# A change to a kernel

A Trainium2 kernel in raw Bass. Each change is traced through the code before it is run; then its result is given, and at the end why.

## The inputs

From the reference program:

~~~python
D_MODEL = 1024
BATCH = 1
SEQ = 512
DEPTH = 2
HEAD_DIM = 64
RET_HEADS = 4
RET_DK = 64
RET_DV = 128
DIL_HEADS = 4
SB_HEADS = 4
MIX_WIDTH = RET_HEADS * RET_DV + DIL_HEADS * HEAD_DIM + SB_HEADS * HEAD_DIM
IN_SIZES = (RET_HEADS * RET_DK, RET_HEADS * RET_DK, RET_HEADS * RET_DV, RET_HEADS * RET_DV,
            DIL_HEADS * HEAD_DIM, DIL_HEADS * HEAD_DIM, DIL_HEADS * HEAD_DIM,
            SB_HEADS * HEAD_DIM, SB_HEADS * HEAD_DIM, SB_HEADS * HEAD_DIM)
IN_WIDTH = sum(IN_SIZES)
D_FF = 2816
BLOCK = 128
RET_CHUNK = 128
WINDOWS = (128, 512, 2048)
DILATIONS = (1, 4, 16)
ROPE_THETA = 10000.0
ALPHA = (2.0 * DEPTH) ** 0.25
BETA = (8.0 * DEPTH) ** -0.25
LN_EPS = 1e-5
GN_EPS = 1e-6
FFN_RES = 0.5
N_MOD = 9
ROT_DIM = HEAD_DIM // 4
ROPE_THETA_2 = 500000.0
A_HEADS = (D_MODEL // 2) // (2 * HEAD_DIM)
B_HEADS = (D_MODEL // 2) // HEAD_DIM
KV_LORA = D_MODEL // 4
IDX_HEADS = 4
IDX_DIM = 64
TOPK_MAX = 256
QBLOCK = 128
C_WIDTH = D_MODEL // 2
CONV_W = 3
def setup_inputs(seed=0):
    out = dict(first_inputs(seed))
    for name, value in second_inputs(seed + 1).items():
        if name != "x":
            out[name + "_2"] = value
    return out
def setup_inputs(seed=0):
    import zlib
    import numpy as np
    out = dict(_drawn_inputs(seed))
    spreads = {}
    factors = {'g_xattn_2': 8.0,
     'g_mem_2': 5.845,
     'gq_x_2': 8.0,
     'gk_x_2': 8.0,
     'lam_q1_2': 6.734,
     'lam_q2_2': 6.533,
     'g_kv_b_2': 5.274,
     'gq_b_2': 8.0,
     'gk_b_2': 8.0,
     'g_kidx_2': 3.614,
     'pool_scale_2': 3.533}
    for name, (base, spread) in spreads.items():
        noise = np.random.default_rng([zlib.crc32(name.encode()), seed]).standard_normal(out[name].shape)
        drawn = base * np.exp(spread * noise) if base else spread * noise
        out[name] = __import__('jax').numpy.asarray(drawn.astype(out[name].dtype))
    for name, factor in factors.items():
        out[name] = (out[name] * factor).astype(out[name].dtype)
    return out
~~~

## The kernel

This version passes the check below. Parts that the changes do not touch are left out, as marked.

~~~python
from contextlib import ExitStack
import numpy as np
import concourse.bass as bass
from concourse import mybir
F32 = mybir.dt.float32
F32R = mybir.dt.float32r
I32 = mybir.dt.int32
ALU = mybir.AluOpType
ACT = mybir.ActivationFunctionType
AXX = mybir.AxisListType.X
P = 128
S = 512
D = 1024
NT = D // P
ALPHA = 4.0 ** 0.25
NEG = -1e30
TAKEN = -3e38
# ... lines 18 to 25 left out
VEC = {}
def _vec_layout():
    at = 0
# ... lines 29 to 46 left out
class Queue:
    def __init__(self, key, eng, sems):
        self.key, self.eng, self.sems = key, eng, sems
        self.n, self.seen = 0, {}
    def __call__(self, waits, fn, sig=True, sem=None):
        need = []
        for k, v in flat(waits):
# ... lines 54 to 56 left out
        if sig and sem is None:
            self.n += 1
        if self.eng is not None:
# ... lines 60 to 62 left out
            if sem is not None:
                ins.then_inc(self.sems[sem], 16)
            elif sig:
                ins.then_inc(self.sems[self.key], 1)
        return (self.key, self.n)
class Slot:
    def __init__(self, ap):
        self.ap, self.w, self.busy = ap, [], False
    def done(self, *tokens):
        self.w = list(tokens)
        self.busy = False
# ... lines 74 to 79 stand in the diff
            s = self.slots[i]
            self.i += 1
            if not s.busy and i < (first or len(self.slots)):
                break
        assert not s.busy
        s.busy = True
        return s
class Prog:
    def __init__(self, nc, dram, out, plan, mem, tag):
        self.nc, self.dram, self.out, self.plan, self.tag = nc, dram, out, plan, tag
        live = plan is not None
# ... lines 91 to 98 left out
        self.HH = mem["HH"]
        self.HL = mem["HL"]
# ... lines 101 to 117 left out
        self.COS2 = mem["COS2"]
        self.SIN2 = mem["SIN2"]
        self.c1 = mem["c1"]
        self.c2 = mem["c2"]
# ... lines 122 to 124 left out
        self.ident = mem["ident"]
# ... lines 126 to 128 left out
        self.perm2 = mem["perm2"]
        self.causal = mem["causal"]
        self.strict = mem["strict"]
        self.blk = mem["blk"]
        self.col1024 = mem["col1024"]
        self.col256 = mem["col256"]
        self.col128 = mem["col128"]
        self.inv = mem["inv"]
        self.nalloc = 0
        self.order = []
        self.banks = Ring([b[:, :] for b in self.psum[0:6]])
        self.held = Ring([b[:, :] for b in self.psum[6:8]])
        self.tmp = Ring([self.TMP[:, i, :] for i in range(self.TMP.shape[1])])
        self.small = Ring([self.SM[:, i, :] for i in range(self.SM.shape[1])])
        self.newt = Slot(None)
        self.yr = Ring([self.NY[:, i, :] for i in range(2)])
        self.ndma = {}
        self.taken = 0
        self.nload = 0
        self.nsplit = 0
        self.stage_w = {}
        self.landed = {}
        self.split_of = {}
        self.wslot = [[], []]
        self.nw = 0
        self.base = []
        self.fill = []
# ... lines 156 to 162 stand in the diff
    def more_tmp(self, ctx, n):
        t = self.alloc(ctx, "xt", [P, n, S])
        new = [Slot(t[:, i, :]) for i in range(n)]
        for x in new:
            x.w = self.base
        self.tmp.slots.extend(new)
        return new
    def less_tmp(self, new):
        assert not any(x.busy for x in new)
        self.tmp.slots = [x for x in self.tmp.slots if x not in new]
    def barrier(self):
        self.base = [(q.key, q.n) for q in (self.pe, self.act, self.dve, self.pool) if q.n]
    def load(self, key, dst, src, waits=()):
        n = self.ndma.get(key, 0) + 1
        self.ndma[key] = n
        self.sp(list(waits), lambda e: e.dma_start(dst, src), sem=key)
        return (key, 16 * n)
    def issue(self, j):
        if j >= len(self.plan):
            return
        name, idx, raw = self.plan[j]
# ... lines 184 to 188 left out
    def split(self, j):
        name, idx, raw = self.plan[j]
# ... lines 191 to 194 left out
        free = self.wslot[ws]
        th = self.act([self.landed[j], free], lambda e: e.activation(wh, src, ACT.Copy))
        cut = n * 5 // 8
        t1 = self.pool([self.landed[j], th, free], lambda e: e.tensor_tensor(
            wl[:, 0:cut], src[:, 0:cut], wh[:, 0:cut].bitcast(F32), ALU.subtract))
        t2 = self.dve([self.landed[j], th, free], lambda e: e.tensor_tensor(
# ... lines 201 to 204 left out
    def take(self, name, idx, raw=False):
# ... lines 206 to 217 left out
        done = 0
# ... lines 219 to 232 left out
        wh, wl, toks, ws = self.split_of[j]
        self.ada_step()
        return j, wh, wl, toks, ws
    def release(self, ch, token):
        if self.ada_sum:
            self.ada_sum()
            self.ada_sum = None
        if self.plan is not None:
            self.wslot[ch[-1]] = [token]
# ... lines 242 to 245 left out
    def mm(self, waits, out, lhsT, rhs, start=True, stop=True, sig=False):
        return self.pe(waits, lambda e: e.matmul(out, lhsT, rhs, start=start, stop=stop,
                                                 skip_group_check=True), sig=sig)
    def mm3(self, waits, out, ah, al, bh, bl, start, stop, sig=False):
        self.mm(waits, out, ah, bh, start, False)
        self.mm([], out, ah, bl, False, False)
        return self.mm([], out, al, bh, False, stop, sig)
    def feat(self, ch, kt, nc_, t, X, xt, N=S, M=P, off=None):
        _, wh, wl, toks, _ = ch
        whv = wh[:, 0:kt * nc_].rearrange("p (k n) -> p k n", k=kt)
        wlv = wl[:, 0:kt * nc_].rearrange("p (k n) -> p k n", k=kt)
        a = t * P if off is None else off
        b = self.banks.get()
        for k in range(kt):
            tok = self.mm3([toks, xt[k], b.w], b.ap[0:M, 0:N], whv[:, k, a:a + M], wlv[:, k, a:a + M],
                           X[0][:, k, 0:N], X[1][:, k, 0:N], k == 0, k == kt - 1, sig=(k == kt - 1))
            if k % 4 == 3:
                self.tick()
        return b, tok
    def feat2(self, ch, kt, X, xt, eager=False, N=S):
        if not eager:
            for t in range(2):
                yield self.feat(ch, kt, 256, t, X, xt, N)
            return
        _, wh, wl, toks, _ = ch
        whv = wh[:, 0:kt * 256].rearrange("p (k n) -> p k n", k=kt)
        wlv = wl[:, 0:kt * 256].rearrange("p (k n) -> p k n", k=kt)
        bs = [self.banks.get(), self.banks.get()]
        tok = [None, None]
        for k in range(kt):
            for t in range(2):
                tok[t] = self.mm3([toks, xt[k], bs[t].w], bs[t].ap[:, 0:N], whv[:, k, t * P:(t + 1) * P],
                                  wlv[:, k, t * P:(t + 1) * P], X[0][:, k, 0:N], X[1][:, k, 0:N],
                                  k == 0, k == kt - 1, sig=(k == kt - 1))
            if k % 2 == 1:
                self.tick()
        yield bs[0], tok[0]
        yield bs[1], tok[1]
    def toks(self, ch, kt, nc_, tiles, X, xt, cols=None, n=None, view=None):
        _, wh, wl, toks, _ = ch
        whv = wh[:, 0:kt * nc_].rearrange("p (k n) -> p k n", k=kt)
        wlv = wl[:, 0:kt * nc_].rearrange("p (k n) -> p k n", k=kt)
        c0, n = (0, nc_) if cols is None else cols
        b = self.banks.get()
        for q, i in enumerate(tiles):
            for k in range(kt):
                tok = self.mm3([toks, xt[k], b.w], b.ap[:, q * n:(q + 1) * n],
                               X[0][:, k, i * P:(i + 1) * P], X[1][:, k, i * P:(i + 1) * P],
                               whv[:, k, c0:c0 + n], wlv[:, k, c0:c0 + n],
                               k == 0, k == kt - 1, sig=(k == kt - 1 and i == tiles[-1]))
            if n == 256:
                self.tick()
        return b, tok
    def parts(self, hi, lo, src, waits, lo_on=None, free=()):
        th = self.act([waits, list(free)], lambda e: e.activation(hi, src, ACT.Copy))
        q = lo_on or self.pool
        tl = q([waits, th, list(free)], lambda e: e.tensor_tensor(lo, src, hi.bitcast(F32), ALU.subtract))
        return [th, tl]
    def stat(self, b, col, step, src, tok, rhs, start, stop, n=1, tiles=4):
        for i in range(tiles):
            t = self.mm([tok, b.w], b.ap[:, i * step + col:i * step + col + n], src[:, i * P:(i + 1) * P],
                        rhs, start if i == 0 else False, stop, sig=(i == tiles - 1))
        return t
    def rsqrt(self, src, n, eps, waits):
        y = self.yr.get()
        d, v, u, a, g, yy = self.dve, self.NV[:, 0:n], self.NU[:, 0:n], self.NA[:, 0:n], self.NG[:, 0:n], y.ap[:, 0:n]
        t = d([waits, (d.key, d.n)], lambda e: e.tensor_scalar(v, src, eps, None, ALU.add))
        read = t
        t = d([t], lambda e: e.tensor_scalar(u, v.bitcast(I32), 1, None, ALU.logical_shift_right))
        t = d([t, y.w], lambda e: e.tensor_scalar(yy.bitcast(I32), u, -1.0, float(0x5F3759DF), ALU.mult, ALU.add))
        for _ in range(3):
            t = d([t], lambda e: e.tensor_tensor(a, yy, yy, ALU.mult))
            t = d([t], lambda e: e.scalar_tensor_tensor(g, a, -0.5, v, ALU.mult, ALU.mult))
            t = d([t], lambda e: e.scalar_tensor_tensor(yy, g, 1.5, yy, ALU.add, ALU.mult))
        return y, t, read
    def spread(self, y, cols, tok, ring=None, tiles=4):
        b = (ring or self.banks).get()
        for i in range(tiles):
            c = cols[i]
            t = self.mm([tok, b.w], b.ap[:, i * P:(i + 1) * P], y[:, c:c + 1].to_broadcast([P, P]),
                        self.ident, sig=(i == tiles - 1))
        return b, t
# ... lines 328 to 331 left out
        ch = self.take("w_ada", l * 36 + c, raw=True)
# ... lines 333 to 336 left out
        ts, last = self.ada_rows(w, c, acc, ch[2])
# ... lines 338 to 354 left out
        ts = self.dve(t, lambda e: e.tensor_tensor(a0, a0, a1, ALU.add))
# ... lines 356 to 369 left out
        at = l * 72 + 2 * c
        dst, bias = self.MOD[:, at:at + 2 * n], self.vec("b_ada", at, 2 * n)
        tm = self.dve([tok, self.vec_t], lambda e: e.tensor_tensor(dst, b.ap[:, 0:2 * n], bias, ALU.add))
# ... lines 373 to 410 left out
    def vec(self, name, i=0, n=1):
        at = VEC[name][0] + i
        return self.VEC[:, at:at + n]
# ... lines 414 to 421 left out
        self.ht = self.to_h(lambda n: [t, tsh, self.x_t[n]], s.ap, sh)
# ... lines 423 to 427 left out
        ht, prev = [], None
# ... lines 429 to 444 left out
        g, tg = self.mod(l, which)
# ... lines 446 to 476 left out
        rd, sq = [], []
# ... lines 478 to 496 left out
        y, t, read = self.rsqrt(var.ap[:, 0:4], 4, 1e-5, [tv])
# ... lines 498 to 500 left out
        last = []
# ... lines 502 to 521 left out
        tv = None
# ... lines 523 to 530 left out
        sq[n][1] = eng([t, u], lambda e: e.tensor_tensor(q.ap, q.ap, r.ap, ALU.add))
# ... lines 532 to 537 left out
        st = self.held.get()
        tv = self.stat(st, 0, 1, acc.ap, ta, self.col1024, True, True)
        acc.done(tv)
        y, t, read = self.rsqrt(st.ap[:, 0:4], 4, 1e-6, [tv])
# ... lines 542 to 544 left out
        b, tb = self.spread(y.ap, range(4), t)
        y.done(tb)
        self.ht = []
# ... lines 548 to 556 left out
    def ffn(self, kind, names, l, groups, update, mean):
        H = (self.HH, self.HL)
        self.barrier()
        base = self.base
        sums = Slot(None)
        with ExitStack() as ctx:
# ... lines 563 to 565 left out
            for gi, (g0, G) in enumerate(groups):
                AH, AL = A[gi % 2]
                at = []
                for m in range(G // 2):
                    idx = l * up_n + g0 // 2 + m
                    if kind == "swiglu":
# ... lines 572 to 580 left out
                        for t in range(2):
                            b, tok = self.feat(ch, 8, 256, t, H, self.ht)
                            q, ts = sl[t]
                            ta = self.dve([tok, ts], lambda e, q=q, b=b: e.tensor_tensor(q.ap, q.ap, b.ap, ALU.mult))
# ... lines 585 to 589 left out
                    else:
                        ch = self.take(names["up"], idx)
                        for t, (b, tok) in enumerate(self.feat2(ch, 8, H, self.ht, gi == 0 and m == 0)):
# ... lines 593 to 595 left out
                            ta = self.dve([ts], lambda e, q=q: e.tensor_tensor(q.ap, q.ap, q.ap, ALU.mult))
# ... lines 597 to 616 left out
        self.barrier()
# ... lines 618 to 642 left out
    def project_out(self, name, idx0, kt, nc_, Y, yt, update, mean):
        sums, done = Slot(None), []
        per = nc_ // P
        for c in range(NT // per):
# ... lines 647 to 652 left out
            if mean:
                last = c == NT // per - 1
# ... lines 655 to 657 left out
        self.hfree = [tok]
        return sums
    def copy_out(self, dst, b, tok, waits=(), scale=None, q=None, src=None):
        src = b.ap if src is None else src
        q = q or self.act
        if q is self.act:
            if scale is None:
                t = q([tok, list(waits)], lambda e: e.activation(dst, src, ACT.Copy))
            else:
                t = q([tok, list(waits)], lambda e: e.activation(dst, src, ACT.Copy, scale=scale))
        else:
            t = q([tok, list(waits)], lambda e: e.tensor_copy(dst, src))
        return t
    def rope(self, x, tok, perm, cos, sin, ctok=()):
        b = self.banks.get()
        tp = self.mm([tok, b.w, list(ctok)], b.ap, perm, x, sig=True)
        q = self.tmp.get()
        t1 = self.dve([tp, q.w, list(ctok)], lambda e: e.tensor_tensor(q.ap, b.ap, sin, ALU.mult))
        b.done(t1)
        t2 = self.pool([tok, tp, list(ctok)], lambda e: e.tensor_tensor(x, x, cos, ALU.mult))
        t3 = self.dve([t1, t2], lambda e: e.tensor_tensor(x, x, q.ap, ALU.add))
# ... lines 679 to 691 stand in the diff
            self.tick()
    def softmax_rows(self, src, n, bias, tok, extra=(), mask_from=None):
        q, sm = self.tmp.get(), self.small.get()
        e_, mx, nm, sm_, rc = q.ap[:, 0:n], sm.ap[:, 0:1], sm.ap[:, 1:2], sm.ap[:, 2:3], sm.ap[:, 3:4]
        if bias is not None:
            t = self.dve([tok, q.w, sm.w, list(extra)], lambda e: e.tensor_tensor_reduce(
                e_, src.ap[:, 0:n], bias, 1.0, -3e38, ALU.add, ALU.max, mx))
            src.done(t)
            t = self.dve([t], lambda e: e.tensor_scalar(nm, mx, -1.0, None, ALU.mult))
            t = self.act([t], lambda e: e.activation(e_, e_, ACT.Exp, bias=nm, accum_out=sm_))
        else:
# ... lines 703 to 707 left out
    def attend(self, Q, K, V, lo, i, n, bias, extra, out, osl, first, last, finish):
        b = self.banks.get()
        tok = self.mm([extra, b.w], b.ap[:, 0:n], Q, K, sig=True)
# ... lines 711 to 718 left out
        for j in range(n // P):
            tt = self.pe([t, b.w], lambda e, j=j: e.transpose(b.ap[:, j * P:(j + 1) * P], e_[:, j * P:(j + 1) * P], self.ident),
                         sig=(j == n // P - 1))
# ... lines 722 to 727 left out
        for j in range(n // P):
            to = self.mm([t, o.w, extra], osl(o), V(j), p.ap[:, j * P:(j + 1) * P], j == 0, j == n // P - 1,
                         sig=(j == n // P - 1))
# ... lines 731 to 733 left out
def consts():
# ... lines 735 to 753 left out
    blk = np.zeros((P, 2), f)
# ... lines 755 to 760 left out
    col = np.zeros((P, 1), f)
# ... lines 762 to 778 left out
    sel = np.zeros((P, 13 * P), f)
    for v in range(13 * P):
        sel[v // 64, v] = 1.0
    ct = np.zeros((P, 64), f)
    for g, wd in enumerate((2, 4, 8, 16)):
        ct[:, g * 16:(g + 1) * 16] = 1.0 / np.minimum(np.arange(16) + 1, wd)
    c2 = {"sel": sel, "count": ct}
    out = []
    for d in (cc, c1, c2):
        at, where = 0, {}
# ... lines 789 to 793 left out
def first_mixer(p, l):
    H = (p.HH, p.HL)
    p.barrier()
    base = p.base
    with ExitStack() as ctx:
# ... lines 799 to 804 left out
        yt = [None] * 8
# ... lines 806 to 808 left out
        def fproj(idx, dst, key, scale=None, eager=False, after=None):
            ch = p.take("w_in", l * 12 + idx)
            r = []
            for t, (b, tok) in enumerate(p.feat2(ch, 8, H, p.ht, eager)):
                r.append(p.copy_out(dst[:, t, :], b, tok, base, scale))
                b.done(r[-1])
            p.release(ch, tok)
            tk[key] = r
# ... lines 817 to 828 left out
        def keep(n, o, to, dst, waits=()):
            t = p.copy_out(dst, o, to, waits)
# ... lines 831 to 903 left out
        def ret_norm():
# ... lines 905 to 907 left out
            for h in range(4):
                dst, t = oh[h]
                tm = p.stat(st, h, 4, dst, t, p.col128, True, True)
# ... lines 911 to 914 left out
            st = p.held.get()
            prev = None
            for h in range(5):
                if h < 4:
                    dst, to = oh[h]
                    b, tb = p.spread(y.ap, [4 * i + h for i in range(4)], t)
                    td = p.dve([tb, to], lambda e: e.tensor_tensor(dst, dst, b.ap, ALU.subtract))
# ... lines 922 to 925 left out
                if prev is not None:
                    q0, ts0 = prev
                    tv = p.stat(st, h - 1, 4, q0.ap, ts0, p.col128, True, True)
                    q0.done(tv)
                prev = (q, ts)
                yield
            y.done(tb)
            y, t, read = p.rsqrt(st.ap[:, 0:16], 16, 1e-6, [tv])
            st.done(read)
            yield
            for h in range(4):
                dst, to = oh[h]
                b, tb = p.spread(y.ap, [4 * i + h for i in range(4)], t)
                g = RG[:, h, :]
                tg = p.pool([tk["rg"][h], to], lambda e: e.tensor_tensor(g, dst, g, ALU.mult))
                td = p.dve([tb, tg], lambda e: e.tensor_tensor(g, g, b.ap, ALU.mult))
# ... lines 942 to 951 left out
        def dil_units():
            for pr in range(2):
# ... lines 954 to 958 left out
                for i in range(4):
                    for c in range(2):
                        n = (i + 1) * P
                        r = slice(64 * c, 64 * c + 64)
                        yield p.attend(
# ... lines 964 to 967 left out
                            lambda o, to, pr=pr: keep(4 + pr, o, to, DQ[:, pr, :]))
# ... lines 969 to 987 left out
        fproj(6, DQ, "dq", 0.125)
        fproj(7, DK, "dk")
        roped(DQ, "dq", "dil")
        roped(DK, "dk", "dil")
        last = tproj(8, DV, 0, "dv")
        p.hfree = [last]
        p.pipeline(dil_units())
        for i, n in enumerate((6, 7, 0, 1, 2, 3, 4, 5)):
            src, t = kept[n]
            yt[n] = p.parts(p.HH[:, n, :], p.HL[:, n, :], src, [t], (p.pool, p.dve)[i % 2], p.hfree)
        s, ts = p.gate(l, 5, 1.0)
        r = p.project_out("w_out", l * 4, 8, 256, H, yt, lambda n, b, tok: p.update_gated(n, b, tok, s, ts), "ln")
        s.done(p.x_t[7])
# ... lines 1001 to 1014 stand in the diff
    base = p.base
    with ExitStack() as ctx:
        QA, KA, VA = (p.alloc(ctx, n, [P, 4, S]) for n in ("qa", "ka", "va"))
        QB, KB, VB = (p.alloc(ctx, n, [P, 4, S]) for n in ("qb", "kb", "vb"))
        QI, KI = p.alloc(ctx, "qi", [P, 2, S]), p.alloc(ctx, "ki", [P, S])
# ... lines 1020 to 1172 stand in the diff
            n = (i + 1) * P
            sub = []
            for c in range(2):
                r = slice(64 * c, 64 * c + 64)
                b = p.banks.get()
                tok = p.mm([qa[h], ka[h], b.w], b.ap[:, 0:n], QA[r, h, i * P:(i + 1) * P], KA[r, h, 0:n], sig=True)
                sub.append(p.softmax_rows(b, n, p.causal[:, 384 - i * P:S], tok))
            yield
            (q0, s0, t0), (q1, s1, t1) = sub
            e0, e1 = q0.ap[:, 0:n], q1.ap[:, 0:n]
            t0 = p.dve([t0], lambda e: e.reciprocal(s0.ap[:, 3:4], s0.ap[:, 2:3]))
            t1 = p.dve([t1], lambda e: e.reciprocal(s1.ap[:, 3:4], s1.ap[:, 2:3]))
            t0 = p.dve([t0], lambda e: e.tensor_scalar(e0, e0, s0.ap[:, 3:4], None, ALU.mult))
            t1 = p.dve([t1, p.lam_t], lambda e: e.tensor_tensor(s1.ap[:, 4:5], s1.ap[:, 3:4], lam, ALU.mult))
# ... lines 1187 to 1192 left out
            for j in range(i + 1):
                tt = p.pe([t, b.w], lambda e, j=j: e.transpose(b.ap[:, j * P:(j + 1) * P], e0[:, j * P:(j + 1) * P], p.ident),
                          sig=(j == i))
            q0.done(tt)
            pt = p.tmp.get()
            t = p.act([tt, pt.w], lambda e: e.activation(pt.ap[:, 0:n], b.ap[:, 0:n], ACT.Copy))
            b.done(t)
            yield
            if not cell:
                cell.append(p.held.get())
            o = cell[0]
            for j in range(i + 1):
                to = p.mm([t, o.w, va], o.ap[:, i * P:(i + 1) * P], VA[:, j, h * P:(h + 1) * P], pt.ap[:, j * P:(j + 1) * P],
                          j == 0, j == i, sig=(j == i))
            pt.done(to)
            if i == 3:
                dst = QA[:, h, :]
# ... lines 1210 to 1254 stand in the diff
        def b_units():
            for pr in range(4):
                cell = []
                def out(cell=cell):
                    if not cell:
                        cell.append(p.held.get())
                    return cell[0]
                for i in range(4):
                    for c in range(2):
                        n = (i + 1) * P
                        r = slice(64 * c, 64 * c + 64)
                        bias = p.causal[:, 384:S] if i == 0 else BM[:, bm_at[i]:bm_at[i] + n]
                        yield p.attend(
                            QB[r, pr, i * P:(i + 1) * P], KB[r, pr, 0:n],
                            lambda j, pr=pr, c=c: VB[:, j, 64 * (2 * pr + c):64 * (2 * pr + c) + 64],
# ... lines 1270 to 1276 stand in the diff
def odd_mixer(p):
    H = (p.HH, p.HL)
    p.barrier()
    base = p.base
    with ExitStack() as ctx:
        GB, GC = p.alloc(ctx, "gb", [P, 4, S]), p.alloc(ctx, "gc", [P, 4, S])
        U = p.alloc(ctx, "u", [P, 4, S + 2])
        Z = p.alloc(ctx, "z", [P, 4, S + 16])
        SA, SB = p.alloc(ctx, "sa", [P, S + 16]), p.alloc(ctx, "sbb", [P, S + 16])
        tz = p.pool([base], lambda e: e.memset(U[:, :, 0:2], 0.0))
        tz2 = p.pool([base], lambda e: e.memset(Z[:, :, 0:16], 0.0))
        tz3 = p.pool([base], lambda e: e.memset(SA[:, 0:16], 0.0))
        tz4 = p.pool([base], lambda e: e.memset(SB[:, 0:16], 0.0))
# ... lines 1290 to 1308 left out
        p.hfree = [tok]
        yt = [None] * 8
# ... lines 1311 to 1318 left out
        ch = p.take("w_pool", 0)
        pv = []
        prev = list(zt)
        for g, wd in enumerate((2, 4, 8, 16)):
# ... lines 1323 to 1331 left out
            t1 = p.dve([t1, p.c2_t], lambda e, q=q, src=src, g=g: e.tensor_tensor(
                q.ap[:, 0:16], src[:, 16:32], p.c2("count")[:, g * 16:(g + 1) * 16], ALU.mult))
            prev = [t1]
            t1 = p.dve([t1], lambda e, q=q, g=g: e.tensor_tensor(q.ap, q.ap, Z[:, g, 16:S + 16], ALU.subtract))
# ... lines 1336 to 1338 left out
            _, wh, wl, toks, _ = ch
# ... lines 1340 to 1348 left out
    p.barrier()
    return r
def cross(p, l, sums):
    H = (p.HH, p.HL)
    p.barrier()
    base = p.base
    M = 256
    with ExitStack() as ctx:
# ... lines 1357 to 1360 left out
        st = p.held.get()
        for k in range(8):
            q = p.tmp.get()
            ts = p.act([tl, q.w], lambda e, q=q, k=k: e.activation(q.ap[:, 0:M], MT[:, k, :], ACT.Square))
            tv = p.stat(st, 0, 1, q.ap, ts, p.col1024, k == 0, k == 7, tiles=2)
            q.done(tv)
        y, t, read = p.rsqrt(st.ap[:, 0:2], 2, 1e-6, [tv])
        st.done(read)
        b, tb = p.spread(y.ap, range(2), t, tiles=2)
# ... lines 1370 to 1400 left out
        y, t, read = p.rsqrt(stk.ap[:, 0:8], 8, 1e-6, [tvk])
# ... lines 1402 to 1412 left out
        pend = []
# ... lines 1414 to 1423 left out
        p.hfree = [tok]
        for n, q, ts in pend:
            tvq = p.stat(stq, n, 4, q.ap, ts, p.col128, True, True)
            q.done(tvq)
        y, t, read = p.rsqrt(stq.ap[:, 0:16], 16, 1e-6, [tvq])
        stq.done(read)
        sg = p.small.get()
        tg = p.dve([sg.w], lambda e: e.tensor_scalar(sg.ap[:, 0:1], p.vec("gq_x", l), 128.0 ** -0.5, None, ALU.mult))
# ... lines 1432 to 1439 left out
        yt = [None] * 4
# ... lines 1441 to 1443 left out
        def units():
            for h in range(4):
                cell = []
                def out(cell=cell):
                    if not cell:
                        cell.append(p.held.get())
                    return cell[0]
                for i in range(4):
                    yield p.attend(QX[:, h, i * P:(i + 1) * P], KX[:, h, :],
                                   lambda j, h=h: VX[:, j, h * P:(h + 1) * P], 0, i, M, None, [qx[h], kx[h], vx], out,
                                   lambda o, i=i: o.ap[:, i * P:(i + 1) * P], i == 0, i == 3,
                                   lambda o, to, h=h: emit(h, o, to))
        p.pipeline(units())
        r = p.project_out("wo_x", l * 2, 4, 512, H, yt, p.update_plain, "rms")
    p.barrier()
# ... lines 1459 to 1466 left out
    tb = p.mm([t, b.w, p.cc_t], b.ap, p.one[0:1, :].to_broadcast([1, P]), r[0:1, :], sig=True)
    ta = p.dve([tb], lambda e: e.tensor_scalar(ang, b.ap, p.inv, None, ALU.mult))
    b.done(ta)
    toks = []
    t = ta
    for dst, shift in ((p.SIN2, 0.0), (p.COS2, 0.25)):
# ... lines 1473 to 1480 left out
        ts = p.act([t, p.base], lambda e, dst=dst: e.activation(dst, r, ACT.Sin))
# ... lines 1482 to 1484 left out
    p.rope_t = toks
# ... lines 1486 to 1489 left out
    tb = p.mm([t, b.w], b.ap[:, 0:2], p.one[0:64, :].to_broadcast([64, P]), s.ap[0:64, 0:2], sig=True)
# ... lines 1491 to 1493 left out
    p.lam_t = p.dve([t], lambda e: e.tensor_scalar(p.LAM[:, 0:1], s.ap[:, 4:5], -(0.8 - 0.6), None, ALU.add))
    s.done(p.lam_t)
def whole(p):
    p.mod_t = {}
    p.vec_t = p.load("vec", p.VEC[:, :], p.dram["vecs"])
# ... lines 1499 to 1527 left out
    p.barrier()
    p.c2_t = p.load("c2", p.C[:, 1024:1024 + p.c2n], p.dram["c2"], p.base)
# ... lines 1530 to 1541 left out
def build(nc, dram, out, tables):
    ctx = ExitStack()
    with ctx:
        def sb(name, shape, dt=F32):
            return ctx.enter_context(nc.sbuf_tensor("s_" + name, shape, dt))
        (cc, ccw), (c1, c1w), (c2, c2w) = tables
# ... lines 1548 to 1550 left out
        mem["HH"], mem["HL"] = sb("hh", [P, NT, S], F32R), sb("hl", [P, NT, S], F32R)
# ... lines 1552 to 1565 left out
        for k, (at, n) in ccw.items():
# ... lines 1567 to 1572 left out
        mem["sems"] = {k: ctx.enter_context(nc.semaphore("q_" + k)) for k in SEMS}
# ... lines 1574 to 1590 left out
    def put(name, parts):
        arr[name] = np.ascontiguousarray(np.concatenate(parts, 0))
# ... lines 1593 to 1601 left out
    order = [e[:, 0:1024], e[:, 1536:2048], e[:, 2048:2560], e[:, 1024:1536]]
    put("w_in_e", [_tiles(w, 256) for w in order])
    ki, wi = e[:, 2560:2624], e[:, 2624:2628]
    put("w_kiwi", [_tiles(np.concatenate([ki, ki, wi], 1), 132)])
    put("w_kv_up", [_tiles(a["w_kv_up_b_2"][0], 1024)])
# ... lines 1607 to 1642 left out
~~~

## The check

Each version is built for the chip and then run in the instruction-level simulator with its race detector on. The run must end, and the outputs must be finite and agree with the reference within bounds. A version can fail by a data race, a semaphore race, a deadlock, NaN or inf, wrong values, a read of memory that it has not written, or a refusal by the build. The simulator fills memory that was never written with NaN and refuses most reads of bytes that still belong to an earlier tile.

## Change 1, to the kernel above

~~~diff
--- before.py
+++ after.py
@@ -74,6 +74,8 @@
 class Ring:
     def __init__(self, aps):
         self.slots, self.i = [Slot(a) for a in aps], 0
+    def free(self):
+        return sum(not s.busy for s in self.slots)
     def get(self, first=None):
         for _ in self.slots:
             i = self.i % len(self.slots)
@@ -156,7 +158,7 @@
         self.hfree = []
         self.ada_acc, self.ada_sum = None, None
         self.every, self.since = 0, 0
-        self.bg, self.active, self.depth = [], [], 5
+        self.bg, self.active, self.depth, self.spare = [], [], 5, 0
     def alloc(self, ctx, name, shape, dt=F32):
         self.nalloc += 1
         return ctx.enter_context(self.nc.sbuf_tensor(f"{name}_{self.tag}{self.nalloc}", shape, dt))
@@ -679,13 +681,19 @@
         q.done(t3)
         return t3
     def tick(self):
-        if self.bg and len(self.active) < self.depth:
+        while self.bg and callable(self.bg[0]) and self.bg[0]():
+            self.bg.pop(0)
+        if (self.bg and not callable(self.bg[0]) and len(self.active) < self.depth
+                and self.tmp.free() >= self.spare):
             self.active.append(self.bg.pop(0))
         keep = []
         for u in self.active:
             if next(u, "end") != "end":
                 keep.append(u)
         self.active = keep
+    def until(self, ready):
+        while not ready():
+            self.tick()
     def pipeline(self, units=()):
         self.bg.extend(units)
         while self.bg or self.active:
@@ -1001,14 +1009,6 @@
         p.less_tmp(extra)
     p.barrier()
     return r
-def head_norms(p, st, ncols, tok, seln):
-    y, t, read = p.rsqrt(st.ap[:, 0:4 * ncols], 4 * ncols, 1e-6, [tok])
-    st.done(read)
-    b = p.banks.get()
-    for i in range(4):
-        tt = p.pe([t, b.w], lambda e, i=i: e.transpose(b.ap[0:seln, i * P:(i + 1) * P],
-                                                       y.ap[:, i * ncols:i * ncols + seln], p.ident), sig=(i == 3))
-    return y, t, b, tt
 def even_mixer(p):
     H = (p.HH, p.HL)
     p.barrier()
@@ -1020,153 +1020,147 @@
         BM = p.alloc(ctx, "bm", [P, 1152])
         RT = p.alloc(ctx, "rt", [32, S])
         WI = p.alloc(ctx, "wi", [P, 4, 4])
-        CK = BM[:, 0:1024].rearrange("p (a n) -> p a n", a=2)
-        NC = 27
-        st = p.held.get()
+        ST = p.alloc(ctx, "stt", [P, 4, 16])
+        more = p.more_tmp(ctx, 1)
+        p.spare, p.depth = 4, 6
+        p.dve([p.c2_t, p.rope_t, p.lam_t], lambda e: e.nop(), sig=False)
         raw = {}
-        def fproj(idx, dst, key, col, stat=True, waits=()):
+        st_t, st_free = [], []
+        rt_free = list(base)
+        pend = []
+        def flush(col=p.blk, n=2):
+            if not pend:
+                return
+            b = p.banks.get()
+            c0 = pend[0][2]
+            w = n * len(pend)
+            for k, (q, ts, c) in enumerate(pend):
+                tv = p.stat(b, c - c0, w, q.ap, ts, col, True, True, n=n)
+                q.done(tv)
+            t = p.dve([tv, st_free, base], lambda e: e.tensor_copy(
+                ST[:, :, c0:c0 + w], b.ap[:, 0:4 * w].rearrange("p (a n) -> p a n", a=4)))
+            b.done(t)
+            st_t.append(t)
+            pend.clear()
+        def squared(b, tok, col):
+            q = p.tmp.get()
+            ts = p.act([tok, q.w], lambda e: e.activation(q.ap, b.ap, ACT.Square))
+            b.done(ts)
+            pend.append((q, ts, col))
+        def fproj(idx, dst, key, col, stat=True, eager=False):
             ch = p.take("w_in_e", idx)
-            for t, (b, tok) in enumerate(p.feat2(ch, 8, H, p.ht, idx == 0)):
-                d = dst[t]
-                tc_ = p.copy_out(d, b, tok, base)
-                last = tc_
+            flush()
+            for t, (b, tok) in enumerate(p.feat2(ch, 8, H, p.ht, eager)):
+                raw[key, t] = p.copy_out(dst[t], b, tok, base)
                 if stat:
-                    q = p.tmp.get()
-                    ts = p.act([tok, q.w], lambda e, q=q, b=b: e.activation(q.ap, b.ap, ACT.Square))
-                    last = ts
-                    if stat == "ckv":
-                        sts.append((q, ts))
-                    else:
-                        pend.append((q, ts, col + 2 * t))
-                b.done(last)
-                raw[key, t] = tc_
+                    squared(b, tok, col + 2 * t)
+                else:
+                    b.done(raw[key, t])
             p.release(ch, tok)
             return tok
-        pend, sts = [], []
-        last_stat = [None]
-        def flush():
-            while pend:
-                q, ts, col = pend.pop(0)
-                tv = p.stat(st, col, NC, q.ap, ts, p.blk, True, True, n=2)
-                q.done(tv)
-                last_stat[0] = tv
-        for i, (X, key, c0) in enumerate(((QA, "qa", 0), (KA, "ka", 8), (QB, "qb", 16))):
-            for c in range(2):
-                fproj(2 * i + c, [X[:, 2 * c, :], X[:, 2 * c + 1, :]], (key, c), c0 + 4 * c)
-                if c:
-                    flush()
-        fproj(6, [CK[:, 0, :], CK[:, 1, :]], ("ckv", 0), 26, "ckv")
-        flush()
-        for i in range(4):
-            for k in range(2):
-                tv = p.mm([sts[k][1], st.w], st.ap[:, i * NC + 26:i * NC + 27], sts[k][0].ap[:, i * P:(i + 1) * P],
-                          p.col256, k == 0, k == 1, sig=(i == 3 and k == 1))
-        for k in range(2):
-            sts[k][0].done(tv)
-        fproj(7, [QI[:, 0, :], QI[:, 1, :]], ("qi", 0), 0, False)
+        def group(n, tiles):
+            y, t, read = p.rsqrt(ST[:, :, 0:n], 4 * n, 1e-6, list(st_t))
+            st_free[:] = [read]
+            st_t.clear()
+            yield
+            b = p.banks.get()
+            for i in range(4):
+                tt = p.pe([t, b.w], lambda e, i=i: e.transpose(b.ap[0:n, i * P:(i + 1) * P],
+                                                               y.ap[:, i * n:(i + 1) * n], p.ident), sig=(i == 3))
+            y.done(tt)
+            t_rt = p.dve([tt, list(rt_free)], lambda e: e.tensor_copy(RT[0:n, :], b.ap[0:n, :]))
+            b.done(t_rt)
+            yield
+            prev = None
+            for k in range(len(tiles) + 1):
+                if k < len(tiles):
+                    x, g, tok, put = tiles[k]
+                    b = p.banks.get()
+                    tb = p.mm([t_rt, b.w, p.c2_t], b.ap, p.c2("sel")[0:n, k * P:(k + 1) * P], RT[0:n, :], sig=True)
+                    t = p.dve([tb, tok], lambda e: e.scalar_tensor_tensor(x, x, g, b.ap, ALU.mult, ALU.mult))
+                    b.done(t)
+                    rt_free[:] = [tb]
+                if prev:
+                    prev[1](p.rope(prev[0], prev[2], p.perm2, p.COS2, p.SIN2, [p.rope_t]))
+                prev = (x, put, t)
+                yield
+        def putter(lst, n):
+            def put(t):
+                lst[n] = t
+            return put
+        ki_t, qi_t = [None], [None, None]
         ch = p.take("w_kiwi", 0)
         b, tok = p.feat(ch, 8, 132, 0, H, p.ht)
         t_ki = p.copy_out(KI[:, :], b, tok, base)
-        q = p.tmp.get()
-        ts = p.act([tok, q.w], lambda e, q=q, b=b: e.activation(q.ap, b.ap, ACT.Square))
-        b.done(ts)
-        pend.append((q, ts, 24))
+        squared(b, tok, 0)
         b, tok = p.toks(ch, 8, 132, [0, 1, 2, 3], H, p.ht, cols=(128, 4))
-        t_wi = p.dve([tok, base], lambda e, b=b: e.tensor_scalar(
+        t_wi = p.dve([tok, base], lambda e: e.tensor_scalar(
             WI[:, :, :], b.ap[:, 0:16].rearrange("p (a n) -> p a n", a=4), 1.0 / 16, None, ALU.mult))
         b.done(t_wi)
         p.release(ch, tok)
+        ch = p.take("w_in_e", 7)
         flush()
-        y, ty, b, tt = head_norms(p, st, NC, [last_stat[0], tv], 26)
-        t_rt = p.dve([tt, base], lambda e, b=b: e.tensor_copy(RT[0:26, :], b.ap[0:26, :]))
-        b.done(t_rt)
+        p.bg.append(group(2, [(KI[:, :], p.vec("g_kidx"), t_ki, putter(ki_t, 0))]))
+        for t, (b, tok) in enumerate(p.feat2(ch, 8, H, p.ht)):
+            raw["qi", t] = p.copy_out(QI[:, t, :], b, tok, base)
+            b.done(raw["qi", t])
+        p.release(ch, tok)
+        p.until(lambda: ki_t[0])
+        bm_at = [None, 0, 256, 640]
+        bm_t = [None] * 4
+        def index():
+            for t in range(2):
+                qi_t[t] = p.rope(QI[:, t, :], raw["qi", t], p.perm2, p.COS2, p.SIN2, [p.rope_t])
+                yield
+            for i in (1, 2, 3):
+                n = (i + 1) * P
+                w = BM[:, bm_at[i]:bm_at[i] + n]
+                tw = None
+                for h in range(4):
+                    r = slice(64 * (h % 2), 64 * (h % 2) + 64)
+                    b = p.banks.get()
+                    tok = p.mm([qi_t, ki_t, b.w], b.ap[:, 0:n], QI[r, h // 2, i * P:(i + 1) * P], KI[r, 0:n], sig=True)
+                    q = p.tmp.get()
+                    t = p.act([tok, q.w], lambda e: e.activation(q.ap[:, 0:n], b.ap[:, 0:n], ACT.Relu))
+                    b.done(t)
+                    s = WI[:, i, h:h + 1]
+                    if h == 0:
+                        tw = p.dve([t, base, t_wi], lambda e: e.tensor_scalar(w, q.ap[:, 0:n], s, None, ALU.mult))
+                    else:
+                        tw = p.dve([t, tw], lambda e: e.scalar_tensor_tensor(w, q.ap[:, 0:n], s, w, ALU.mult, ALU.add))
+                    q.done(tw)
+                    if h % 2:
+                        yield
+                tw = p.dve([tw], lambda e: e.tensor_tensor(w, w, p.causal[:, 384 - i * P:S], ALU.add))
+                s = p.small.get()
+                for r in range(16):
+                    tm = p.dve([tw, s.w], lambda e: e.max(s.ap[:, 0:8], w))
+                    tw = p.dve([tm], lambda e: e.match_replace(w, s.ap[:, 0:8], w, TAKEN))
+                    yield
+                s.done(tw)
+                bm_t[i] = p.dve([tw], lambda e: e.tensor_scalar(w, w, -2e38, NEG, ALU.is_gt, ALU.mult))
+        p.bg.append(index())
+        small = p.small.get()
+        tg = p.dve([small.w, p.vec_t], lambda e: e.tensor_scalar(small.ap[:, 0:1], p.vec("gq_a"), 0.125, None, ALU.mult))
+        tg = p.dve([tg], lambda e: e.tensor_scalar(small.ap[:, 1:2], p.vec("gq_b"), 0.125, None, ALU.mult))
+        for i, (X, key) in enumerate(((QA, "qa"), (KA, "ka"))):
+            for c in range(2):
+                fproj(2 * i + c, [X[:, 2 * c, :], X[:, 2 * c + 1, :]], (key, c), 8 * i + 4 * c)
+        qa, ka, qb, kb = ([None] * 4 for _ in range(4))
         va = []
-        hlast = None
         for c in range(2):
             ch = p.take("w_in_e", 8 + c)
+            if c == 0:
+                flush()
+                order = [(QA, "qa", small.ap[:, 0:1], qa), (KA, "ka", p.vec("gk_a"), ka)]
+                p.bg.append(group(16, [(X[:, n, :], g, [raw[(key, n // 2), n % 2], tg], putter(lst, n))
+                                       for X, key, g, lst in order for n in range(4)]))
             for i in (0, 2):
                 b, tok = p.toks(ch, 8, 256, [i, i + 1], H, p.ht)
                 va.append(p.copy_out(VA[:, i:i + 2, 256 * c:256 * c + 256], b, tok, base,
                                      src=b.ap.rearrange("p (a n) -> p a n", a=2)))
                 b.done(va[-1])
             p.release(ch, tok)
-        p.hfree = [tok]
-        b, tb = p.spread(y.ap, [NC * i + 26 for i in range(4)], ty)
-        y.done(tb, tt)
-        ct = []
-        for k in range(2):
-            q = p.tmp.get()
-            g = p.vec("g_kv_b", k)
-            t = p.dve([tb, q.w, raw[("ckv", 0), k]], lambda e, q=q, g=g, k=k, b=b: e.scalar_tensor_tensor(
-                q.ap, CK[:, k, :], g, b.ap, ALU.mult, ALU.mult))
-            ck_read = t
-            ct.append(p.parts(p.HH[:, k, :], p.HL[:, k, :], q.ap, [t], p.dve, p.hfree))
-            q.done(*ct[k])
-        b.done(t)
-        def normed(X, rowtile, g, tok, rt_t, rt=RT, rows=26):
-            b = p.banks.get()
-            tb = p.mm([rt_t, b.w, p.c2_t], b.ap, p.c2("sel")[0:rows, rowtile * P:(rowtile + 1) * P], rt[0:rows, :], sig=True)
-            t = p.dve([tb, tok], lambda e: e.scalar_tensor_tensor(X, X, g, b.ap, ALU.mult, ALU.mult))
-            b.done(t)
-            return p.rope(X, t, p.perm2, p.COS2, p.SIN2, [p.rope_t]), tb
-        small = p.small.get()
-        g8 = small.ap[:, 0:2]
-        tg = p.dve([small.w, p.vec_t], lambda e: e.tensor_scalar(small.ap[:, 0:1], p.vec("gq_a"), 0.125, None, ALU.mult))
-        tg = p.dve([tg], lambda e: e.tensor_scalar(small.ap[:, 1:2], p.vec("gq_b"), 0.125, None, ALU.mult))
-        qa = [normed(QA[:, n, :], n, small.ap[:, 0:1], [raw[("qa", n // 2), n % 2], tg], t_rt)[0] for n in range(4)]
-        ka = [normed(KA[:, n, :], 4 + n, p.vec("gk_a"), raw[("ka", n // 2), n % 2], t_rt)[0] for n in range(4)]
-        ch = p.take("w_kv_up", 0)
-        stb = p.held.get()
-        for n in range(4):
-            b, tok = p.feat(ch, 2, 1024, n, H, ct)
-            raw["kb", n] = p.copy_out(KB[:, n, :], b, tok, base)
-            q = p.tmp.get()
-            ts = p.act([tok, q.w], lambda e, q=q, b=b: e.activation(q.ap, b.ap, ACT.Square))
-            b.done(ts)
-            tvb = p.stat(stb, 2 * n, 8, q.ap, ts, p.blk, True, True, n=2)
-            q.done(tvb)
-        vb = []
-        for i in range(4):
-            b, tok = p.toks(ch, 2, 1024, [i], H, ct, cols=(512, 512))
-            vb.append(p.copy_out(VB[:, i, :], b, tok, base))
-            b.done(vb[-1])
-        p.release(ch, tok)
-        p.hfree = [tok]
-        ki, tlast = normed(KI[:, :], 12, p.vec("g_kidx"), t_ki, t_rt)
-        qi = [p.rope(QI[:, t, :], raw[("qi", 0), t], p.perm2, p.COS2, p.SIN2, [p.rope_t]) for t in range(2)]
-        bm_at = [None, 0, 256, 640]
-        bm_t = [None] * 4
-        qb = [None] * 4
-        def index(i):
-            n = (i + 1) * P
-            w = p.tmp.get()
-            tw = None
-            for h in range(4):
-                r = slice(64 * (h % 2), 64 * (h % 2) + 64)
-                b = p.banks.get()
-                tok = p.mm([qi, ki, b.w], b.ap[:, 0:n], QI[r, h // 2, i * P:(i + 1) * P], KI[r, 0:n], sig=True)
-                q = p.tmp.get()
-                t = p.act([tok, q.w], lambda e, q=q, b=b: e.activation(q.ap[:, 0:n], b.ap[:, 0:n], ACT.Relu))
-                b.done(t)
-                s = WI[:, i, h:h + 1]
-                if h == 0:
-                    tw = p.dve([t, w.w, t_wi], lambda e, q=q, s=s: e.tensor_scalar(w.ap[:, 0:n], q.ap[:, 0:n], s, None, ALU.mult))
-                else:
-                    tw = p.dve([t, tw], lambda e, q=q, s=s: e.scalar_tensor_tensor(
-                        w.ap[:, 0:n], q.ap[:, 0:n], s, w.ap[:, 0:n], ALU.mult, ALU.add))
-                q.done(tw)
-            tw = p.dve([tw], lambda e: e.tensor_tensor(w.ap[:, 0:n], w.ap[:, 0:n], p.causal[:, 384 - i * P:S], ALU.add))
-            yield
-            s = p.small.get()
-            for r in range(16):
-                tm = p.dve([tw, s.w], lambda e: e.max(s.ap[:, 0:8], w.ap[:, 0:n]))
-                tw = p.dve([tm], lambda e: e.match_replace(w.ap[:, 0:n], s.ap[:, 0:8], w.ap[:, 0:n], TAKEN))
-                if r % 4 == 3:
-                    yield
-            s.done(tw)
-            bm = BM[:, bm_at[i]:bm_at[i] + n]
-            bm_t[i] = p.dve([tw, ck_read], lambda e: e.tensor_scalar(bm, w.ap[:, 0:n], -2e38, NEG, ALU.is_gt, ALU.mult))
-            w.done(bm_t[i])
         lam = p.LAM[:, 0:1]
         o_raw = {}
         def a_unit(h, i, cell):
@@ -1210,45 +1204,92 @@
                 t = p.copy_out(dst, o, to)
                 o.done(t)
                 o_raw[h] = (dst, t)
-        qb = [normed(QB[:, n, :], 8 + n, small.ap[:, 1:2], [raw[("qb", n // 2), n % 2], tg], t_rt)[0] for n in range(4)]
-        small.done(qb[3])
-        y, ty, b, tt = head_norms(p, stb, 8, [tvb], 8)
-        t_rt2 = p.dve([tt, (p.pe.key, p.pe.n)], lambda e, b=b: e.tensor_copy(RT[0:8, :], b.ap[0:8, :]))
-        b.done(t_rt2)
-        y.done(tt)
-        kb = [normed(KB[:, n, :], n, p.vec("gk_b"), raw["kb", n], t_rt2, rows=8)[0] for n in range(4)]
-        def spaced(g, k):
-            for _ in g:
-                for _ in range(k):
-                    yield
-        def units():
+        def a_units():
             for h in range(4):
                 cell = []
-                if h < 3:
-                    yield spaced(index(h + 1), 1)
                 for i in range(4):
                     yield a_unit(h, i, cell)
-        p.pipeline(units())
+        p.bg.append(lambda: ka[3])
+        p.bg.extend(a_units())
+        fproj(6, [KB[:, 0, :], KB[:, 1, :]], ("ckv", 0), 0)
+        sq, pend[:] = list(pend), []
+        ct = []
+        def compressed():
+            b = p.banks.get()
+            for i in range(4):
+                for k in range(2):
+                    tv = p.mm([sq[k][1], b.w], b.ap[:, i:i + 1], sq[k][0].ap[:, i * P:(i + 1) * P],
+                              p.col256, k == 0, k == 1, sig=(i == 3 and k == 1))
+            for k in range(2):
+                sq[k][0].done(tv)
+            yield
+            y, t, read = p.rsqrt(b.ap[:, 0:4], 4, 1e-6, [tv])
+            b.done(read)
+            yield
+            b, tb = p.spread(y.ap, range(4), t)
+            y.done(tb)
+            cs = []
+            for k in range(2):
+                q, x = p.tmp.get(), KB[:, k, :]
+                t = p.dve([tb, q.w, raw[("ckv", 0), k]], lambda e: e.scalar_tensor_tensor(
+                    q.ap, x, p.vec("g_kv_b", k), b.ap, ALU.mult, ALU.mult))
+                cs.append((q, t))
+            b.done(t)
+            yield
+            held.extend(cs)
+        held = []
+        p.bg.insert(0, compressed())
+        for c in range(2):
+            last = fproj(4 + c, [QB[:, 2 * c, :], QB[:, 2 * c + 1, :]], ("qb", c), 4 * c)
+        p.hfree = [last]
+        p.until(lambda: held)
+        for k, (q, t) in enumerate(held):
+            ct.append(p.parts(p.HH[:, k, :], p.HL[:, k, :], q.ap, [t], p.dve, p.hfree))
+            q.done(*ct[k])
+        ch = p.take("w_kv_up", 0)
+        flush()
+        for n in range(4):
+            b, tok = p.feat(ch, 2, 1024, n, H, ct)
+            raw["kb", n] = p.copy_out(KB[:, n, :], b, tok, base)
+            squared(b, tok, 8 + 2 * n)
+            if n % 2:
+                flush()
+            p.tick()
+        order = [(QB, lambda n: raw[("qb", n // 2), n % 2], small.ap[:, 1:2], qb), (KB, lambda n: raw["kb", n], p.vec("gk_b"), kb)]
+        p.bg.insert(0, group(16, [(X[:, n, :], g, [at(n), tg], putter(lst, n))
+                                  for X, at, g, lst in order for n in range(4)]))
+        vb = []
+        for i in range(4):
+            b, tok = p.toks(ch, 2, 1024, [i], H, ct, cols=(512, 512))
+            vb.append(p.copy_out(VB[:, i, :], b, tok, base))
+            b.done(vb[-1])
+            p.tick()
+        p.release(ch, tok)
+        p.hfree = [tok]
         yt = [None] * 8
-        st = p.held.get()
-        for h in range(4):
-            dst, t = o_raw[h]
-            q = p.tmp.get()
-            ts = p.act([t, q.w], lambda e, dst=dst, q=q: e.activation(q.ap, dst, ACT.Square))
-            tv = p.stat(st, h, 4, q.ap, ts, p.col128, True, True)
-            q.done(tv)
-        y, t, read = p.rsqrt(st.ap[:, 0:16], 16, 1e-6, [tv])
-        st.done(read)
-        sg = p.small.get()
-        tg = p.dve([sg.w], lambda e: e.tensor_scalar(sg.ap[:, 0:1], p.vec("g_sub_a"), 0.8, None, ALU.mult))
-        for h in range(4):
-            dst, to = o_raw[h]
-            b, tb = p.spread(y.ap, [4 * i + h for i in range(4)], t)
-            td = p.dve([tb, to, tg, tv], lambda e, dst=dst, b=b: e.scalar_tensor_tensor(dst, dst, sg.ap[:, 0:1], b.ap, ALU.mult, ALU.mult))
-            b.done(td)
-            yt[h] = p.parts(p.HH[:, h, :], p.HL[:, h, :], dst, [td], p.pool, p.hfree)
-        y.done(tb)
-        sg.done(td)
+        def a_norm():
+            sg = p.small.get()
+            tg = p.dve([sg.w], lambda e: e.tensor_scalar(sg.ap[:, 0:1], p.vec("g_sub_a"), 0.8, None, ALU.mult))
+            st = p.banks.get()
+            for h in range(4):
+                dst, t = o_raw[h]
+                q = p.tmp.get()
+                ts = p.act([t, q.w], lambda e: e.activation(q.ap, dst, ACT.Square))
+                yield
+                tv = p.stat(st, h, 4, q.ap, ts, p.col128, True, True)
+                q.done(tv)
+            y, t, read = p.rsqrt(st.ap[:, 0:16], 16, 1e-6, [tv])
+            st.done(read)
+            yield
+            for h in range(4):
+                dst, to = o_raw[h]
+                b, tb = p.spread(y.ap, [4 * i + h for i in range(4)], t)
+                td = p.dve([tb, to, tg, tv], lambda e: e.scalar_tensor_tensor(dst, dst, sg.ap[:, 0:1], b.ap, ALU.mult, ALU.mult))
+                b.done(td)
+                yt[h] = p.parts(p.HH[:, h, :], p.HL[:, h, :], dst, [td], p.pool, p.hfree)
+                yield
+            y.done(tb)
+            sg.done(td)
         def emit(n, o, to):
             yt[n] = p.parts(p.HH[:, n, :], p.HL[:, n, :], o.ap, [to], p.dve, p.hfree)
             o.done(*yt[n])
@@ -1270,7 +1311,14 @@
                             0, i, n, bias, [qb[pr], kb[pr], vb, bm_t[i]], out,
                             lambda o, r=r, i=i: o.ap[r, i * P:(i + 1) * P], i == 0, i == 3 and c == 1,
                             lambda o, to, pr=pr: emit(4 + pr, o, to))
+        p.bg.append(lambda: len(o_raw) == 4)
+        p.bg.append(a_norm())
+        p.bg.append(lambda: kb[3] and bm_t[3])
         p.pipeline(b_units())
+        small.done(p.dve([], lambda e: e.nop()))
+        p.less_tmp(more)
+        p.spare, p.depth = 0, 5
+        p.barrier()
         r = p.project_out("w_out_e", 0, 8, 256, H, yt, p.update_plain, "rms")
     p.barrier()
     return r
~~~

### Trace

1. Hunks in order.
   - `Ring.free` counts slots that are not busy. `Prog` gains `spare`.
   - `tick` pops callable gates from `bg` and starts a unit only if `tmp.free() >= spare`. `until` ticks in a loop.
   - `head_norms` goes. `even_mixer` gains `ST` [P,4,16] and one more tmp slot, and sets `spare, depth = 4, 6`.
   - `flush`, `squared`, `fproj` and `group` replace the `held` bank `st` (27 columns) with short-lived banks copied to `ST`. `index` works in `BM` itself.
   - `ckv` moves from `BM` to `KB[:, 0:2]`. `compressed`, the second `group` and `a_norm` become background units.
   - At the tail, a DVE `nop` frees `small`, then come `less_tmp` and a barrier.

2. Gates in `tick`. Could `pipeline` spin for ever on a false gate? `lambda: ka[3]` follows the first `group` in `bg`. `len(o_raw) == 4` follows all 16 `a_unit`s. `kb[3] and bm_t[3]` follows the second group, inserted at index 0, and `index`. Each producer is started before its gate is at the head, so the loop ends. A generator object is not callable, so it is not taken for a gate. Waits name tokens already issued, so no wait cycle appears.

3. Statistics columns. `fproj` passes `8*i + 4*c`, and `squared` adds `2*t`: QA tile n is at column 2n, KA tile n at 8+2n. `flush` writes `ST[:, :, c0:c0+4]` for c0 = 0, 4, 8, 12; the last flush comes after `take("w_in_e", 8)`, before the group is appended. All 16 columns are written. `sel` row `v // 64` gives tile k rows 2k and 2k+1, which matches. In `flush` the second `stat` starts with `start=True` on a bank holding the first one's columns; the Trainium skill (PSUM) says that this clears bits and not data, and the first columns are complete, so nothing is lost.

4. Reuse of `ST` and `RT`. Could a flush overwrite `ST` before a group reads it? The ki group is finished by `p.until(lambda: ki_t[0])`. The QA/KA group gets 8 ticks in the VA loop (`if n == 256: self.tick()`), and its first step issues the rsqrt that sets `st_free`. The next flush with pending items is in `fproj(5)`, and waits `st_free`. `RT` rewrites wait `list(rt_free)`, the last selector matmul. Closed.

5. Shape of the rsqrt source. `p.rsqrt(ST[:, :, 0:n], 4 * n, ...)` reads [P,4,n], while `v` is `NV[:, 0:4n]`, two-dimensional. For n=2 the source is strided by 16 and cannot be merged to one free dimension. The element counts agree (8 and 64), and the order a-major matches `y.ap[:, i*n:(i+1)*n]`. The engine streams both patterns alike. Whether the builder demands equal ranks is not printed; a refusal remains possible.

6. `KB` as home of `ckv`. `copy_out` writes KB[:,0:2]; `compressed` reads them on DVE into two tmp slots; `parts` splits those into HH/HL[:,0:2] after `p.hfree=[last]`, the last matmul of `fproj(5)`, which is the last reader of H. Then `feat(ch, 2, 1024, 0, H, ct)` leads to a copy into KB[:,0,:]. That copy waits `tok`, whose matmuls waited `ct[0]` and `ct[1]`, which waited both DVE reads. Closed. `sq` takes the two ckv squares out of `pend`, and `compressed` reduces them with col256, start at k=0 for each i, each column complete before the next start.

7. Snapshot of tokens in `b_units`. `pipeline` runs `self.bg.extend(units)`, which evaluates `[qb[pr], kb[pr], vb, bm_t[i]]` at once. The second group needs 11 steps (rsqrt, RT, nine loop trips), but the VB loop gives only four `p.tick()` calls, so most of `qb`, `kb` and probably `bm_t[3]` are still `None`. Passing code already passes `bm_t[0] = None`, so None is dropped and the wait is missing. Does PE read QB/KB unordered? The gate fixes only issue order; some other PE wait on DVE must come after `kb[3]`.

8. Count of ticks, from the appending of the first group, without tmp delays:

   | Event | Tick |
   |---|---|
   | `ka[3]` set | 11 |
   | First `a_unit` | 12 |
   | `compressed` starts | 13 |
   | a1 to a7 (`fproj(4)`, `fproj(5)`) | 14–20 |
   | a8 to a11 (KB loop) | 21–24 |
   | Second group starts | 25 |
   | a12 to a14 | 26–28 |
   | a15 starts in `pipeline` | 29 |
   | Group ends with `kb[3]` | 35 |

   `a_unit` has two or more printed yields, one part being left out, so a15 ends near tick 32. `a_norm` then starts near 33, makes four yields in its square loop, and issues rsqrt near 37. Its `spread` makes PE wait that DVE token. DVE counts rise in order, so this wait covers `kb[3]` and every earlier QB/KB rope write. `spare` delays hold back the a units queued behind the group too, and `a_norm` behind them; the last a units' transposes then also make PE wait DVE tokens later than `kb[3]`. The order rests on schedule and not on a token, but it holds by this count.

9. `bm_t` under the same snapshot. `BM` is written and read on DVE. `index` takes about 56 steps and may finish just before the gate opens. The first b units have i=0 and use `p.causal`; their softmax chain, `t = self.dve([t], ...)`, waits DVE tokens later than the `bm_t[3]` mask write before an i=3 unit reads BM. Closed.

10. Resources across yields. `a_norm` holds one bank and later one `yr` slot; `group` and `compressed` each hold a `yr` slot over one yield. By the table the second group frees its `y` long before `a_norm`, so two slots suffice. The `held` ring of two serves consecutive heads, since units issue in order and i=3 frees its bank in the same step. The tmp ring size is left out; units start only with four free. Space grows by 256 + 2048 bytes per partition; the total cannot be formed.

11. The H buffers at the end. `a_norm` is appended after `p.hfree = [tok]` of the VB matmuls, so its writes to HH/HL[:,0:4] follow the last reader of the compressed tiles. `emit` writes tiles 4 to 7 after the same token.

12. The tail `p.dve([], lambda e: e.nop())` signals the DVE semaphore. The Trainium skill (PSUM) warns that an increment on a nop can fire before earlier engine work completes. The last op before it is the `tl` of the last `emit`, token n−1, which `project_out` waits through `yt`; the nop's increment could meet n−1 early. Whether this builder's `nop` is sequencer-only is not printed, and the Trainium skill notes that an `ENGINE_NOP` does reach the engine. This stays a possible semaphore race, not a certain one.

13. Weighing. No fault is certain. The riskiest new access is the PE read of QB/KB in `b_units` with absent tokens; it is covered by PE's waits in the last `a_unit`s' transposes, on DVE tokens issued after `kb[3]`. Behind it come the signalling nop and the rank of the rsqrt source. The forecast is a pass, with a race as the main alternative.

Verdict before the run: it passes the check (chance of passing: 60 in 100).

### Result

The version failed with a semaphore race.

~~~text
SemaphoreRace: PE (I-20618) waits for semaphore $102 q_dve >= 2373, which can be met by DVE (I-20578) (incremented it to 2373) and also by DVE (I-20579) (incremented it to 2374): on hardware the wait may pass after either.
~~~

## Trying a fix

Step 12 found this fault. Likely I-20578, count 2373, is the last `emit` subtraction that PE I-20618 waits for, and I-20579, count 2374, is the unwaited signalling `nop`. `small` needs a token from a real operation after its reads: `qb[3]`. The other printed `nop` signals nothing.

~~~diff
--- before.py
+++ after.py
@@ -1316,5 +1316,5 @@
         p.bg.append(lambda: kb[3] and bm_t[3])
         p.pipeline(b_units())
-        small.done(p.dve([], lambda e: e.nop()))
+        small.done(qb[3])
         p.less_tmp(more)
         p.spare, p.depth = 0, 5
~~~

The extra increment disappears, so no unordered operation can reach 2373. `qb[3]` is set before `b_units` starts, and its DVE count is later than every read of both columns of `small`. DVE counts after this point fall by one, which the queue computes itself. The remaining risk is the absent `qb`, `kb` and `bm_t` tokens in `b_units`; the tick count makes a race there less likely. Chance of passing: 85 in 100.

The patched version passed the check.

The run confirms that the `nop`'s increment was the fault; on a chip the patched version was not run. The patch cures it by removing that increment. That PE I-20618 waits for the last `emit` subtraction stays inferred, since the matmul lines of `project_out` are left out. It leaves the absent tokens of `b_units` as they were, with no race reported. "`qb[3]` is set before `b_units` starts" is loose to the point of false: `self.bg.extend(units)` exhausts that generator at once, and only its units start after the gate `kb[3] and bm_t[3]`.

## Why change 1 failed

The Trainium skill (PSUM) gives the rule: a nop's increment is no completion signal, because the sequencer waits only for earlier instructions to be dispatched. Before the change, `small.done(qb[3])` reused a token of real work and added no increment here. On a chip, if `e.nop()` is the sequencer instruction the skill describes, PE could read an unfinished `HL` tile and give wrong values; not run.

The trace in hindsight. Step 12 held the cause and then closed as "a possible semaphore race, not a certain one", because the builder's `nop` was taken as unknown. The cited section already calls `nop` sequencer-only, and the race detector needs only that the order be unproven. Step 13 then ranked it behind the QB/KB reads and forecast a pass.

Step 7's absent tokens stay in the patched version, as `p.pipeline(b_units())` is unchanged; it passed, so the simulator reported no race there. Step 10's 2048 bytes for one more tmp slot, and 256 for `ST`, are right. Step 5's rank doubt was no refusal, since the version built and ran.

To carry over. When a change adds a `nop` whose increment goes to an engine's counting semaphore, check every wait for a count up to and including the nop's own. Such a wait for less than the nop's own count, for work that the waiter does not yet know complete, is safe only if the nop's increment is ordered after the wait, or after the completion of the engine work that the wait stands for; the nop's place in the queue does not show that the preceding engine instruction has finished.
